# A change to a kernel

A Trainium2 kernel in Tile for eight cores. Each change is traced through the code before it is run; then its result is given, and at the end why.

## The inputs

From the reference program:

~~~python
D_MODEL = 1024
BATCH = 1
SEQ = 256
DEPTH = 2
N_MOD = 6
CONV_CH = 512
CONV_WIDTH = 31
N_HEADS = 8
HEAD_DIM = 64
ATTN_W = N_HEADS * HEAD_DIM
IDX_HEADS = 8
IDX_DIM = 32
TOPK_MAX = 256
Q_BLOCK = 128
ROPE_THETA = 10000.0
INDEX_SCALE = (IDX_DIM ** -0.5) * (IDX_HEADS ** -0.5)
N_BRANCH = 2
N_GROUPS = 4
EXPERTS_PER_GROUP = 8
N_EXPERTS = N_GROUPS * EXPERTS_PER_GROUP
TOP_K_INNER = 2
D_EXPERT = 256
EPS = 1e-6
IN_SIZES = (CONV_CH, CONV_CH, ATTN_W, HEAD_DIM, HEAD_DIM, IDX_HEADS * IDX_DIM, IDX_DIM, IDX_HEADS, N_BRANCH * D_MODEL)
N_IN = 2 * CONV_CH + ATTN_W + 2 * HEAD_DIM + IDX_HEADS * IDX_DIM + IDX_DIM + IDX_HEADS + N_BRANCH * D_MODEL
kernel_name = "hybrid_conformer_dsa_hmoe_adaln"
_drawn_inputs = setup_float32
def setup_float32(seed: int = 0) -> dict:
    key = jax.random.key(0)
    ks = jax.random.split(key, 32)
    f32 = jnp.float32
    def nrm(k, shape, scale):
        return jax.random.normal(k, shape, f32) * scale
    D = D_MODEL
    return {
        "x": nrm(ks[0], (BATCH, SEQ, D), 1.0),
        "c": nrm(ks[1], (BATCH, D), 1.0),
        "w_ada": nrm(ks[2], (DEPTH, D, N_MOD * D), 0.5 * D ** -0.5),
        "b_ada": nrm(ks[3], (DEPTH, N_MOD * D), 0.02),
        "g_norm1": 1.0 + nrm(ks[4], (DEPTH, D), 0.02),
        "w_in": nrm(ks[5], (DEPTH, D, N_IN), D ** -0.5),
        "q_norm_g": 1.0 + nrm(ks[6], (DEPTH, HEAD_DIM), 0.02),
        "k_norm_g": 1.0 + nrm(ks[7], (DEPTH, HEAD_DIM), 0.02),
        "conv_w": nrm(ks[8], (DEPTH, CONV_WIDTH, CONV_CH), CONV_WIDTH ** -0.5),
        "conv_b": nrm(ks[9], (DEPTH, CONV_CH), 0.02),
        "conv_ln_g": 1.0 + nrm(ks[10], (DEPTH, CONV_CH), 0.02),
        "conv_ln_b": nrm(ks[11], (DEPTH, CONV_CH), 0.02),
        "w_conv_out": nrm(ks[12], (DEPTH, CONV_CH, D), CONV_CH ** -0.5),
        "b_conv_out": nrm(ks[13], (DEPTH, D), 0.02),
        "w_attn_out": nrm(ks[14], (DEPTH, ATTN_W, D), ATTN_W ** -0.5),
        "w_out": nrm(ks[15], (DEPTH, D, D), D ** -0.5),
        "g_norm2": 1.0 + nrm(ks[16], (DEPTH, D), 0.02),
        "w_group": nrm(ks[17], (DEPTH, D, N_GROUPS), D ** -0.5),
        "b_group": nrm(ks[18], (DEPTH, N_GROUPS), 0.01),
        "w_router": nrm(ks[19], (DEPTH, D, N_EXPERTS), D ** -0.5),
        "b_router": nrm(ks[20], (DEPTH, N_EXPERTS), 0.01),
        "w_gate": nrm(ks[21], (DEPTH, N_EXPERTS, D, D_EXPERT), D ** -0.5),
        "w_up": nrm(ks[22], (DEPTH, N_EXPERTS, D, D_EXPERT), D ** -0.5),
        "w_down": nrm(ks[23], (DEPTH, N_EXPERTS, D_EXPERT, D), D_EXPERT ** -0.5),
    }
def setup_float32(seed=0):
    import zlib
    import numpy as np
    out = dict(_drawn_inputs(seed))
    spreads = {}
    factors = {'g_norm1': 5.105,
     'q_norm_g': 8.0,
     'k_norm_g': 8.0,
     'conv_b': 6.818,
     'conv_ln_g': 5.895,
     'conv_ln_b': 8.0,
     'b_conv_out': 8.0,
     'g_norm2': 3.167,
     'b_group': 8.0,
     'b_router': 6.659}
    for name, (base, spread) in spreads.items():
        noise = np.random.default_rng([zlib.crc32(name.encode()), seed]).standard_normal(out[name].shape)
        drawn = base * np.exp(spread * noise) if base else spread * noise
        out[name] = __import__('jax').numpy.asarray(drawn.astype(out[name].dtype))
    for name, factor in factors.items():
        out[name] = (out[name] * factor).astype(out[name].dtype)
    return out
def setup_inputs():
    return {k: jnp.asarray(v).astype(jnp.bfloat16) for k, v in setup_float32(0).items()}
~~~

## The kernel

This version passes the check below. Parts that the changes do not touch are left out, as marked.

~~~python
import numpy as np
import concourse.bass as bass
from concourse import mybir
F32 = mybir.dt.float32
BF = mybir.dt.bfloat16
F16 = mybir.dt.float16
I32 = mybir.dt.int32
AF = mybir.ActivationFunctionType
ALU = mybir.AluOpType
AX = mybir.AxisListType
G8 = [list(range(8))]
ALL = ("core_a", "core_b", "hbm")
BIG = 1e30
REPL = -3e38
EPS = 1e-6
CAP = 48
def input_shard_spec():
    return {
        "x": (None, ALL, None),
        "w_ada": (None, None, ALL),
        "b_ada": (None, ALL),
        "conv_w": (None, None, ALL),
# ... lines 23 to 30 left out
def _tables():
    def rope(dim):
        inv = (np.float32(10000.0) ** (-np.arange(0, dim, 2, dtype=np.float32) / np.float32(dim))).astype(np.float32)
        ang = np.arange(256, dtype=np.float32)[:, None] * inv[None, :]
        c, s = np.cos(ang).astype(np.float32).T, np.sin(ang).astype(np.float32).T
        rep = 128 // dim
        return np.tile(np.concatenate([c, c], 0), (rep, 1)), np.tile(np.concatenate([s, s], 0), (rep, 1))
    def perm(dim):
        m = np.zeros((128, 128), np.float32)
        h = dim // 2
        for b in range(0, 128, dim):
            for i in range(h):
                m[b + i + h, b + i] = -1.0
                m[b + i, b + i + h] = 1.0
        return m
# ... lines 46 to 48 left out
    ident = np.eye(128, dtype=np.float32)
# ... lines 50 to 55 left out
    dup32[:32, 128:] = np.tile(perm32[:32, :32], (1, 4))
    dup64 = np.zeros((128, 256), np.float32)
    dup64[:64, :128] = np.tile(np.eye(64), (1, 2))
    dup64[:64, 128:] = np.tile(perm64[:64, :64], (1, 2))
# ... lines 60 to 71 left out
    iota = np.tile(np.concatenate([np.arange(1, CAP + 1), -np.ones(64 - CAP)]).astype(np.float32), (128, 1))
# ... lines 73 to 75 left out
def kernel(tc, ins, outs):
    nc = tc.nc
    V, S, PE, GP, SP = nc.vector, nc.scalar, nc.tensor, nc.gpsimd, nc.sync
# ... lines 79 to 84 left out
    with ExitStack() as es:
# ... lines 86 to 90 left out
        psy = es.enter_context(tc.psum_pool(name="psy", bufs=1))
        es.enter_context(tc.manual_schedule(engines={mybir.EngineType.PE, mybir.EngineType.SP, mybir.EngineType.DVE, mybir.EngineType.Activation, mybir.EngineType.Pool}))
        class Act:
            keep = {"x", "qb", "vt", "tg", "mc", "maddb", "ho", "h2", "iqb", "kia", "pT", "P", "G", "gt", "cmt", "selp", "hg", "Yh", "h2g0", "h2g1", "cmh", "cslot", "ys", "sq", "xA", "rd", "rs", "rsy", "t2", "t3"}
            def tile(self, shape, dt, name=None, tag=None, bufs=None):
                n = int(np.prod(shape[1:])) * (4 if dt == F32 else 2)
                if tag is None or tag in self.keep or n < 128:
                    return pool_a.tile(shape, dt, name=name, tag=tag or name, bufs=bufs or 1)
                cls, nb = (("r1k", 8) if n <= 1024 else ("r2k", 5) if n <= 2048 else ("r4k", 3) if n <= 4096 else ("r8k", 2))
                return pool_a.tile(shape, dt, name=name, tag=cls, bufs=nb)
        pool_a = act
        act = Act()
        def pt(shape, dt=F32, name="pst"):
            return ps.tile(shape, dt, name=name, tag="ps")
        def warm(n):
            t = pt([128, 2, 128], name="warm")
            for _ in range(n):
                PE.matmul(t[:], lhsT=identb, rhs=identb.unsqueeze(1).broadcast_to([128, 2, 128]), start=True, stop=True)
        after = [None]
        def ld(out, in_):
            d = SP.dma_start(out=out, in_=in_)
            if after[0] is not None:
                tc.add_manual_dep(d.ins, after[0].ins.name, mybir.DependencyInfo(mybir.DependencyClass.Sync, mybir.DependencyReason.DATA), reason="load window")
            return d
        crow = cst.tile([8, 128], BF, name="crow")
        S.dma_start(out=crow[:], in_=ins["c"][0, :].rearrange("(r p) -> r p", p=128))
        cb = cst.tile([128, cb_np.shape[1]], BF, name="cb")
# ... lines 118 to 123 left out
        def load_ada(l, pieces=range(4)):
            if l not in w_ada:
                w_ada[l] = wp1.tile([128, 8, 768], BF, name="w_ada", tag="w_ada")
            for hh in pieces:
                ld(w_ada[l][:, 2 * hh:2 * hh + 2, :], ins["w_ada"][l, 256 * hh:256 * hh + 256, :].rearrange("(c p) n -> p c n", p=128))
        xrow = cst.tile([32, 1024], BF, name="xrow", tag="xrow")
        rows1 = cst.tile([48, 128], BF, name="rows1")
        rows2 = cst.tile([94, 128], BF, name="rows2")
# ... lines 132 to 145 left out
        cf = cst.tile([128, cf_np.shape[1]], F32, name="cf")
        idf = cst.tile([128, 128], F32, name="idf")
        V.tensor_copy(out=idf[:], in_=identb)
        id2 = cst.tile([128, 64], BF, name="id2")
        V.tensor_tensor(out=id2[:], in0=cb[:, 0:64], in1=cb[:, 64:128], op=ALU.add)
        ident = idf[:]
# ... lines 152 to 156 left out
        own = cst.tile([128, 4, 32], F32, name="own")
        onesb = cst.tile([1, 256], BF, name="onesb")
        V.memset(onesb[:], 1.0)
        onesD = cst.tile([128, 128], F32, name="onesD")
        V.memset(onesD[:], 1.0 / 1024)
        eps0 = cst.tile([32, 2], F32, name="eps0")
        V.memset(eps0[:], 0.0)
        V.memset(eps0[:, 1:2], EPS)
        onesS = cst.tile([128, 2], F32, name="onesS")
# ... lines 166 to 168 left out
        ones1 = cst.tile([128, 1], F32, name="ones1")
        V.memset(ones1[:], 1.0)
        onesh = cst.tile([128, 1], F16, name="onesh")
        V.memset(onesh[:], 1.0)
        ones64 = cst.tile([64, 128], F32, name="ones64")
        V.memset(ones64[:], 1.0 / 64)
        epst = cst.tile([128, 1], F32, name="epst")
        V.memset(epst[:], EPS)
        eps64 = cst.tile([128, 1], F32, name="eps64")
        V.memset(eps64[:], 64 * EPS)
        mhalf = cst.tile([128, 2], F32, name="mhalf")
        V.memset(mhalf[:], -0.5)
        dume = cst.tile([1, 1], F32, name="dume")
        hhs = []
        for e in range(4):
            t = cst.tile([128, 2, 2, 64], F16, name=f"hh{e}")
            GP.memset(t[:], 0.0)
            hhs.append(t)
        W = {}
        wi = ins["w_in"]
        def kc(ap):
            return ap.rearrange("(c p) n -> p c n", p=128)
        def load_w1(l, a=0, b=4):
            if a == 0:
                W[l] = dict(qkvi=wp1.tile([128, 8, 936], BF, name="w_qkvi", tag="w_qkvi"))
            qkvi = W[l]["qkvi"]
            ld(qkvi[:, 2 * a:2 * b, 512:936], kc(wi[l, 256 * a:256 * b, 1536:1960]))
        def load_q(l, a, b):
            ld(W[l]["qkvi"][:, 2 * a:2 * b, 0:512], kc(wi[l, 256 * a:256 * b, 1024:1536]))
        def load_ab(l):
            ab = wp1.tile([128, 8, 2, 64], BF, name="w_ab", tag="w_ab")
            ld(ab[:, :, 0, :], kc(wi[l, :, bass.ds(pid * 64, 64)]))
            ld(ab[:, :, 1, :], kc(wi[l, :, bass.ds(pid * 64 + 512, 64)]))
            W[l].update(ab=ab)
        def load_w2(l):
            gt = wp1.tile([128, 8, 2, 128], BF, name="w_gt", tag="w_gt")
            ld(gt[:, :, 0, :], kc(wi[l, :, bass.ds(pid * 128 + 1960, 128)]))
            ld(gt[:, :, 1, :], kc(wi[l, :, bass.ds(pid * 128 + 2984, 128)]))
            co = wp1.tile([128, 8, 128], BF, name="w_co", tag="w_co")
            for v in range(2):
                ld(co[64 * v:64 * v + 64], ins["w_conv_out"][l, :, :].rearrange("(b p) n -> p b n", p=64))
            ao = wp1.tile([128, 4, 128], BF, name="w_ao", tag="w_ao")
            ld(ao[:], kc(ins["w_attn_out"][l, :, :]))
            W[l].update(gt=gt, co=co, ao=ao)
        def load_rt(l):
            rt = wp1.tile([128, 8, 36], BF, name="w_rt", tag="w_rt")
            ld(rt[:, :, 0:4], kc(ins["w_group"][l, :, :]))
            ld(rt[:, :, 4:36], kc(ins["w_router"][l, :, :]))
            W[l].update(rt=rt)
        def load_w3(l, pieces=range(4)):
            if "wo" not in W[l]:
                W[l]["wo"] = wp1.tile([128, 8, 1024], BF, name="w_o", tag="w_o")
            wo = W[l]["wo"]
            for hh in pieces:
                ld(wo[:, 2 * hh:2 * hh + 2, :], kc(ins["w_out"][l, 256 * hh:256 * hh + 256, :]))
        def load_g(l, e):
            g = moe.tile([128, 8, 256], BF, name="w_g", tag="w_g")
            ld(g[:], ins["w_gate"][l, e, :, :].rearrange("(c p) n -> p c n", p=128))
            exq[(l, e)] = [g]
        def load_u(l, e):
            u = moe.tile([128, 8, 256], BF, name="w_u", tag="w_u")
            ld(u[:], ins["w_up"][l, e, :, :].rearrange("(c p) n -> p c n", p=128))
            exq[(l, e)].append(u)
        def load_gu(l, e):
            load_g(l, e)
            load_u(l, e)
        def load_d(l, e):
            d = moe.tile([128, 2, 1024], BF, name="w_d", tag="w_d")
            ld(d[:], ins["w_down"][l, e, :, :].rearrange("(c p) n -> p c n", p=128))
            exq[(l, e)].append(d)
        def load_e(l, e):
            load_gu(l, e)
            load_d(l, e)
        def xchg(out, in_, kind, pat):
            with tc.collective(replica_groups=G8, shared_outs=[out[:]], sems=1) as cc:
                (recv,) = cc.sems
                n = cc.remote_dma_broadcast_einops(out[:], in_[:], remote_sem=recv, **{kind: pat})
                return cc.wait_inc(recv, n, acquire=[out[:]])
        def rsq(dst, src, eps=epst, exp_next=False):
            y0 = act.tile(list(dst.shape), F32, name="rsy", tag="rsy")
            S.activation(y0[:], src[:], AF.Sqrt, bias=eps[:dst.shape[0]])
            if exp_next:
                S.activation(dume[:], epst[0:1], AF.Exp)
            V.reciprocal(out=dst[:], in_=y0[:])
        def split(hi, lo, src):
            V.tensor_copy(out=hi, in_=src)
            V.tensor_tensor(out=lo, in0=src, in1=hi, op=ALU.subtract)
        def transposed(rows, n, nm):
            p = pt([128, n])
            PE.matmul(p[:], lhsT=rows[:], rhs=identb[0:n, 0:n], start=True, stop=True)
            col = cst.tile([128, n], F32, name=nm)
            V.tensor_copy(out=col[:], in_=p[:])
            return col
        ccol = transposed(crow, 8, "ccol")[:]
        th = act.tile([128, 8], F32, name="c_th")
        S.activation(th[:], ccol, AF.Tanh, scale=0.5)
        sc = act.tile([128, 8], F32, name="c_s")
        V.scalar_tensor_tensor(out=sc[:], in0=th[:], scalar=1.0, in1=ccol, op0=ALU.add, op1=ALU.mult)
        sc2 = act.tile([128, 8], F32, name="c_s2")
        V.tensor_scalar(out=sc2[:], in0=sc[:], scalar1=0.5, scalar2=None, op0=ALU.mult)
        chl = cst.tile([128, 8, 2], F16, name="chl")
# ... lines 270 to 273 left out
        def ada_mm(l, hooks=()):
            pm = pt([128, 6, 4, 2])
            for hf in range(4):
                if hf < len(hooks):
                    hooks[hf]()
                for m in range(6):
                    for k in range(2):
                        PE.matmul(pm[:, m, hf, :], lhsT=w_ada[l][:, 2 * hf + k, 128 * m:128 * m + 128], rhs=chl[:, 2 * hf + k, :], start=k == 0, stop=k == 1)
            ada_p[l] = pm
        def ada_fin(l):
            pm = ada_p[l]
            mo = cst.tile([128, 6], F32, name=f"modo{l}")
            d = V.tensor_reduce(out=mo[:], in_=pm[:].rearrange("p m a b -> p m (a b)"), axis=AX.X, op=ALU.add)
            mo2 = cst.tile([128, 6], F32, name=f"modp{l}")
            V.tensor_tensor(out=mo2[:], in0=mo[:], in1=bacol[l], op=ALU.add)
            ma = cst.tile([128, 8, 6], F32, name=f"moda{l}")
            moda[l] = ma[:].rearrange("p r i -> p (r i)")
            ada_t[l] = (ma, mo2)
            return d
        def ada_use(l, parts=(0, 1)):
            m = moda[l]
            for i, (j, g) in enumerate(((8, g1col[l]), (32, g2col[l]))):
                if i not in parts:
                    continue
                A = cst.tile([128, 8], F32, name=f"A{l}{i}")
# ... lines 299 to 302 left out
            hg = cst.tile([128, 8], F32, name=f"hg{l}")
            V.tensor_scalar(out=hg[:], in0=m[:, 16:24], scalar1=0.5, scalar2=None, op0=ALU.mult)
            hgate[l] = hg
        cau = cst.tile([32, 256], F32, name="cau", tag="cau")
        caub = cst.tile([32, 256], BF, name="caub")
        brow = cst.tile([1, 2, 64 + 128 + 36], BF, name="brow")
        col2b = cst.tile([128, 62], BF, name="col2b")
        lnh = cst.tile([64, 32], F32, name="lnh")
        dgs = {}
        def build_dg(i, a=0, b=31):
            if a == 0:
                dgs[i] = wp1.tile([128, 31, 64], BF, name="dg", tag="dg")
            GP.tensor_tensor(out=dgs[i][:, a:b], in0=id2[:].unsqueeze(1).broadcast_to([128, b - a, 64]),
                             in1=col2b[:, 31 * i + a:31 * i + b].unsqueeze(2).broadcast_to([128, b - a, 64]), op=ALU.mult)
        def norm_stats(x):
            sq = act.tile([128, 8, 32], F32, name="sq", tag="sq")
            S.activation(sq[:], x[:], AF.Square)
            return sq
        def norm_sum(sq):
            rd = act.tile([128, 32], F32, name="rd", tag="rd")
            V.tensor_reduce(out=rd[:], in_=sq[:].rearrange("p c t -> p t c"), axis=AX.X, op=ALU.add)
            pr = pt([128, 32])
            PE.matmul(pr[:], lhsT=onesD[:], rhs=rd[:], start=True, stop=True)
            return pr
        def norm_scale(x, l, i):
            xA = act.tile([128, 8, 32], F32, name="xA", tag="xA")
            V.tensor_tensor(out=xA[:], in0=x[:], in1=modA[(l, i)][:].unsqueeze(2).broadcast_to([128, 8, 32]), op=ALU.mult)
            return xA
        def norm_apply(xA, rs, l, i, nm, ax=1):
            t2 = act.tile([128, 8, 32], F32, name="t2", tag="t2")
            V.tensor_tensor(out=t2[:], in0=xA[:], in1=rs[:].unsqueeze(ax).broadcast_to([128, 8, 32]), op=ALU.mult)
            ho = act.tile([128, 2, 8, 32], F16, name=nm, tag=nm)
            shb = moda[l][:, 24 * i:24 * i + 8].unsqueeze(2).broadcast_to([128, 8, 32])
            V.tensor_tensor(out=ho[:, 0], in0=t2[:], in1=shb, op=ALU.add)
            t3 = act.tile([128, 8, 32], F32, name="t3", tag="t3")
            V.tensor_tensor(out=t3[:], in0=t2[:], in1=shb, op=ALU.add)
            V.tensor_tensor(out=ho[:, 1], in0=t3[:], in1=ho[:, 0], op=ALU.subtract)
            return ho
        def norm_h(x, l, i, nm):
            sq = norm_stats(x)
            xA = norm_scale(x, l, i)
            pr = norm_sum(sq)
            rs = act.tile([128, 32], F32, name="rs", tag="rs")
            rsq(rs, pr, exp_next=i == 1)
            warm(13 if i == 0 else 14)
            return norm_apply(xA, rs, l, i, nm)
# ... lines 349 to 351 left out
        x = act.tile([128, 8, 32], F32, name="x", tag="x", bufs=2)
        V.tensor_copy(out=x[:], in_=px[:])
        rs0 = act.tile([128, 32], F32, name="rs", tag="rs")
        sq0 = norm_stats(x)
        def stats0():
            rsq(rs0, norm_sum(sq0))
        col1 = cst.tile([128, 48], F32, name="col1")
        def cols0():
            p = pt([128, 48])
            PE.matmul(p[:], lhsT=rows1[:], rhs=identb[0:48, 0:48], start=True, stop=True)
            V.tensor_copy(out=col1[:], in_=p[:])
# ... lines 363 to 369 left out
        after[0] = ada_fin(0)
# ... lines 371 to 374 left out
        cfb = wp1.tile([128, cf_np.shape[1]], BF, name="cfb", tag="w_o")
# ... lines 376 to 378 left out
        ld(cb[:, 128:], cb_d[:, 128:])
        ld(cau[:], cau_d[bass.ds(pid, 1), :, :].rearrange("o q s -> (o q) s"))
        ld(brow[:, :, 0:64], ins["conv_b"][:, :].unsqueeze(0))
        ld(brow[:, :, 64:192], ins["b_conv_out"][:, :].unsqueeze(0))
        ld(brow[:, :, 192:196], ins["b_group"][:, :].unsqueeze(0))
        ld(brow[:, :, 196:228], ins["b_router"][:, :].unsqueeze(0))
        V.tensor_scalar(out=col2b[:], in0=p2[:, 32:94], scalar1=0.5, scalar2=None, op0=ALU.mult)
        V.tensor_scalar(out=lnh[:], in0=p2[0:64, 0:32], scalar1=0.5, scalar2=None, op0=ALU.mult)
        xr = act.tile([128, 8, 32], F32, name="xA", tag="xA")
        V.tensor_tensor(out=xr[:], in0=x[:], in1=rs0[:].unsqueeze(1).broadcast_to([128, 8, 32]), op=ALU.mult)
        ctq, ctk = [], []
        def build_ct(l):
            for lst, nm, j in ((ctk, "ctk", 46), (ctq, "ctq", 44)):
                ct = cst.tile([128, 2, 32], F32, name=f"{nm}{l}")
                GP.tensor_scalar(out=ct[:], in0=own[:, 0:2, :], scalar1=col1[:, j + l:j + l + 1], scalar2=None, op0=ALU.mult)
                lst.append(ct)
# ... lines 395 to 402 left out
        for l in range(2):
# ... lines 404 to 406 left out
            hah = act.tile([128, 8, 8, 32], F16, name="hah", tag="hah")
            hal = act.tile([128, 8, 8, 32], F16, name="hal", tag="hal")
            kia = act.tile([128, 8, 2, 32], F32, name="kia", tag="kia")
            vt = act.tile([128, 2, 64], F32, name="vt", tag="vt")
            blk1 = tc.collective(replica_groups=G8, shared_outs=[hah[:], kia[:], hal[:], vt[:]], sems=4)
            cc1 = blk1.__enter__()
            nh = cc1.remote_dma_broadcast_einops(hah[:], ho[:, 0], remote_sem=cc1.sems[3], repeat="R p c t -> S p R c t")
            if l == 0:
                build_dg(0, 16, 31)
            KV = [(k, v) for v in range(2) for k in range(8)]
            HA = (hah, hal)
            def comb(p, shape, nm):
                t = act.tile(shape, F32, name=nm, tag=nm)
                pat = "p m v t -> p m t v" if len(shape) == 3 else "p v t -> p t v"
                V.tensor_reduce(out=t[:], in_=p[:].rearrange(pat), axis=AX.X, op=ALU.add)
                return t
            def mm_own(dst, c0, n):
                for k in range(8):
                    PE.matmul(dst, lhsT=w["qkvi"][:, k, c0:c0 + n], rhs=ho[:, :, k, :], start=k == 0, stop=k == 7)
# ... lines 426 to 429 left out
            kvs = act.tile([128, 2, 32], F32, name="kvs", tag="kvs")
            kv0 = comb(pkv, [128, 32], "kv0")
            ks = act.tile([64, 32], F32, name="ks", tag="ks")
            S.activation(ks[:], kv0[0:64], AF.Square)
            kc2 = act.tile([64, 2, 32], F32, name="kc2", tag="kc2")
            V.tensor_tensor(out=kc2[:], in0=kv0[0:64].unsqueeze(1).broadcast_to([64, 2, 32]), in1=ctk[l][0:64], op=ALU.mult)
            ikw = comb(pikw, [40, 32], "ikw")
            ic = act.tile([32, 2, 32], F32, name="ic", tag="ic")
# ... lines 438 to 449 left out
            mm_own(piq[:, 1], 768, 128)
            cc1.wait_inc(cc1.sems[3], nh, acquire=[hah[:]])
            pab = psy.tile([128, 256], F32, name="pab", tag="yp0")
            def ab(v, a=0, b=8):
                for k in range(a, b):
                    PE.matmul(pab[:], lhsT=w["ab"][:, k].rearrange("p a n -> p (a n)"), rhs=HA[v][:, :, k, :], start=(k, v) == (0, 0), stop=(k, v) == (7, 1))
            if l == 0:
                warm(1)
            else:
                ab(0)
            psc = psy.tile([32, 256], F32, name="psc", tag="yp1")
            if l == 0:
                PE.matmul(psc[:], lhsT=ident[0:32, 0:32], rhs=cau[:], start=True, stop=False)
            kr = act.tile([128, 32], F32, name="kr", tag="kr")
# ... lines 464 to 466 left out
            iq0 = comb(piq, [128, 2, 32], "iq0")
            nk = cc1.remote_dma_broadcast_einops(kia[:], kvs[:], remote_sem=cc1.sems[0], repeat="R p f t -> S p R f t")
            nl = cc1.remote_dma_broadcast_einops(hal[:], ho[:, 1], remote_sem=cc1.sems[1], repeat="R p c t -> S p R c t")
            iqc = act.tile([128, 2, 2, 32], F32, name="iqc", tag="iqc")
            for i in range(2):
                V.tensor_tensor(out=iqc[:, i], in0=iq0[:], in1=own[:, 2 + i, :].unsqueeze(1).broadcast_to([128, 2, 32]), op=ALU.mult)
            iwm = act.tile([40, 4, 32], F32, name="iwm", tag="iwm")
            V.tensor_tensor(out=iwm[32:40], in0=ikw[32:40].unsqueeze(1).broadcast_to([8, 4, 32]), in1=hj.unsqueeze(2).broadcast_to([8, 4, 32]), op=ALU.mult)
            piqr = pt([128, 2, 32])
            for i, pm_ in enumerate((ident, perm32)):
                PE.matmul(piqr[:], lhsT=pm_, rhs=iqc[:, i], start=i == 0, stop=i == 1)
            piw = pt([128, 2])
            PE.matmul(piw[:], lhsT=iwm[32:40].rearrange("p j q -> p (j q)"), rhs=ht, start=True, stop=True)
            if l == 0:
                ab(0)
            else:
                PE.matmul(psc[:], lhsT=ident[0:32, 0:32], rhs=cau[:], start=True, stop=False)
            iqb = act.tile([128, 2, 4, 32], F32, name="iqb", tag="iqb")
# ... lines 485 to 491 left out
            else:
# ... lines 493 to 495 left out
                gcol = cst.tile([128, 1], F32, name="gcol")
                SP.dma_start(out=gcol[:], in_=moda[1][:, bass.ds(pid + 40, 1)])
            iw = act.tile([128, 2], F32, name="iw", tag="iw")
            V.tensor_copy(out=iw[:], in_=piw[:])
            selw = act.tile([128, 2, 32], F32, name="selw", tag="selw")
            for t in range(2):
                V.tensor_scalar(out=selw[:, t], in0=selj, scalar1=iw[:, t:t + 1], scalar2=None, op0=ALU.mult)
            gh = act.tile([128, 286], F16, name="gh", tag="gh")
            GP.memset(gh[:, 0:30], 0.0)
            if l == 0:
                build_ct(1)
            rel = act.tile([128, 2, 256], F32, name="rel", tag="rel")
            cc1.wait_inc(cc1.sems[0], nk, acquire=[kia[:]])
            prl = [pt([128, 256]) for t in range(2)]
            for t in range(2):
# ... lines 511 to 513 left out
            for t in range(2):
                PE.matmul(psc[:], lhsT=selw[:, t], rhs=rel[:, t, :], start=False, stop=t == 1)
            cc1.wait_inc(cc1.sems[1], nl, acquire=[hal[:]])
            ab(1)
            pvo = pt([32, 64])
            PE.matmul(pvo[:], lhsT=kv0[64:128], rhs=ident[64:128, 64:128], start=True, stop=True)
            tb = act.tile([64, 256], F32, name="tb", tag="tb")
            S.activation(tb[:], pab[64:128, :], AF.Tanh, scale=0.5)
            vo = act.tile([32, 64], F32, name="vo", tag="vo")
            S.copy(vo[:], pvo[:])
            nv = cc1.remote_dma_broadcast_einops(vt[:], vo[:], remote_sem=cc1.sems[2], repeat="R (p u) d -> S (R p) u d", sizes=dict(u=2))
            cc1.wait_inc(cc1.sems[2], nv, acquire=[vt[:]])
            blk1.__exit__(None, None, None)
            glu = act.tile([64, 256], F32, name="glu", tag="glu")
            def do_glu():
                V.scalar_tensor_tensor(out=glu[:], in0=tb[:], scalar=1.0, in1=pab[0:64, :], op0=ALU.add, op1=ALU.mult)
                S.copy(gh[0:64, 30:286], glu[:])
            if l == 0:
                GP.tensor_copy(out=caub[:], in_=cau[:])
            wk = act.tile([32, 256], F32, name="wk", tag="wk")
            def topk(it, mid=None):
                m8 = act.tile([32, 8], F32, name="m8", tag="m8", bufs=2)
                src = psc if it == 0 else wk
                V.max(out=m8[:], in_=src[:])
                if mid is not None:
                    mid()
                V.match_replace(out=wk[:], in_to_replace=m8[:], in_values=src[:], imm_value=REPL)
            pg = psy.tile([128, 2, 256], F32, name="pg", tag="yp2")
            tg = act.tile([128, 2, 256], F32, name="tg", tag="tg")
            gmm = [(g, k, v) for g in range(2) for k, v in KV]
            def gates(n):
                for _ in range(n):
                    g, k, v = gmm.pop(0)
                    PE.matmul(pg[:, g, :], lhsT=w["gt"][:, k, g, :], rhs=HA[v][:, :, k, :], start=(k, v) == (0, 0), stop=(k, v) == (7, 1))
            for it in range(2):
                topk(it)
            do_glu()
            topk(2)
            V.tensor_tensor(out=gh[64:128, 30:286], in0=glu[:], in1=gh[0:64, 30:286], op=ALU.subtract)
            for it in range(3, 8):
                topk(it)
            if l == 0:
                warm(8)
            pq = psy.tile([128, 4, 2, 32], F32, name="pq", tag="yp3")
            for m in range(4):
                mm_own(pq[:, m], 128 * m, 128)
            ql = act.tile([128, 2, 4, 32], F32, name="ql", tag="ql")
            for v in range(2):
                S.copy(ql[:, v], pq[:, :, v])
            q0 = act.tile([128, 4, 32], F32, name="q0", tag="q0")
            GP.tensor_tensor(out=q0[:], in0=ql[:, 0], in1=ql[:, 1], op=ALU.add)
            qc = act.tile([128, 2, 4, 32], F32, name="qc", tag="qc")
            for i in range(2):
                GP.tensor_tensor(out=qc[:, i], in0=q0[:], in1=ctq[l][:, i].unsqueeze(1).broadcast_to([128, 4, 32]), op=ALU.mult)
            qsb = act.tile([128, 4, 2, 32], F32, name="qsb", tag="qsb")
            for e in range(2):
                S.activation(qsb[:, :, e], q0[:], AF.Square, scale=mask2[:, e:e + 1])
            maddb = act.tile([32, 256], BF, name="maddb", tag="maddb")
            V.tensor_scalar(out=maddb[:], in0=wk[:], scalar1=REPL, scalar2=-BIG, op0=ALU.not_equal, op1=ALU.mult)
            pc = pt([64, 256])
            PE.matmul(pc[:], lhsT=brow[:, l, 0:64], rhs=onesb[:], start=True, stop=False)
            if l == 1:
                warm(6)
            def conv(a, b):
                for i in range(a, b):
                    PE.matmul(pc[:], lhsT=dgs[l][:, i, :], rhs=gh[:, i:i + 256], start=False, stop=i == 30)
            conv(0, 16)
            pqr = pt([128, 4, 32])
            for i, pm_ in enumerate((ident, perm64)):
                PE.matmul(pqr[:], lhsT=pm_, rhs=qc[:, i], start=i == 0, stop=i == 1)
            pqn = pt([128, 2])
            for t in range(2):
                PE.matmul(pqn[:, t:t + 1], lhsT=qsb[:, 2 * t:2 * t + 2].rearrange("p a e q -> p (a e q)"), rhs=ones1[:], start=True, stop=True)
            qb = act.tile([128, 4, 2, 32], F32, name="qb", tag="qb")
            for e in range(2):
                S.activation(qb[:, :, e, :], pqr[:], AF.Copy, scale=mask2[:, e:e + 1])
            qn = act.tile([128, 2], F32, name="qn", tag="qn")
            S.activation(qn[:], pqn[:], AF.Identity, bias=eps64[:])
            qsc = act.tile([128, 2], F32, name="qsc", tag="qsc")
            GP.tensor_tensor(out=qsc[:], in0=qn[:], in1=mhalf[:], op=ALU.pow)
            nqsc = act.tile([128, 2], F32, name="nqsc", tag="nqsc")
            GP.tensor_scalar(out=nqsc[:], in0=qsc[:], scalar1=-1.0, scalar2=None, op0=ALU.mult)
            conv(16, 31)
            cy = act.tile([64, 256], F32, name="cy", tag="cy")
            S.copy(cy[:], pc[:])
            cas = act.tile([128, 8, 32], F32, name="cas", tag="cas")
            ca = cas[0:64]
            cza = pool_a.tile([128, 8, 8, 32], F16, name="cza", tag="r8k", bufs=2)
            oa = act.tile([128, 8, 2, 4, 32], F16, name="oa", tag="oa")
            blk3 = tc.collective(replica_groups=G8, shared_outs=[ca, oa[:], cza[:]], sems=3)
            cc3 = blk3.__enter__()
            n = cc3.remote_dma_broadcast_einops(ca, cy[:], remote_sem=cc3.sems[2], rearrange="R p (S t) -> S p R t")
            wca = cc3.wait_inc(cc3.sems[2], n, acquire=[ca])
            after[0] = wca
            if l == 0:
# ... lines 609 to 612 left out
            pS = [psy.tile([128, 256], F32, name=f"pS{t}", tag=f"yp{t}") for t in range(2)]
            for t in range(2):
                PE.matmul(pS[t][:], lhsT=qb[:, 2 * t:2 * t + 2].rearrange("p a e q -> p (a e q)"), rhs=kia[:, :, 0, :], start=True, stop=False)
                PE.matmul(pS[t][:], lhsT=rep, rhs=caub[:], start=False, stop=False)
                PE.matmul(pS[t][:], lhsT=rep, rhs=maddb[:], start=False, stop=True)
            gates(2)
            S.activation(cas[64:128], ca, AF.Square)
            P = act.tile([128, 2, 256], F32, name="P", tag="P")
            sm = act.tile([128, 2], F32, name="sm", tag="sm")
            dgi = act.tile([128, 2, 128], F32, name="dgi", tag="dgi")
            for t in range(2):
                mx = act.tile([128, 1], F32, name="mx", tag="mx", bufs=2)
                V.tensor_reduce(out=mx[:], in_=pS[t][:], axis=AX.X, op=ALU.max)
                nm = act.tile([128, 1], F32, name="nmx", tag="nmx", bufs=2)
# ... lines 627 to 631 left out
            mus = act.tile([32, 2], F32, name="mus", tag="mus")
            mu2 = act.tile([32, 1], F32, name="mu2", tag="mu2")
            V.tensor_tensor(out=mus[:], in0=pst[:], in1=eps0[:], op=ALU.add)
            GP.tensor_tensor(out=mu2[:], in0=mus[:, 0:1], in1=mus[:, 0:1], op=ALU.mult)
            GP.tensor_tensor(out=mu2[:], in0=mus[:, 1:2], in1=mu2[:], op=ALU.subtract)
            GP.tensor_tensor(out=mus[:, 1:2], in0=mu2[:], in1=mhalf[0:32, 0:1], op=ALU.pow)
            pbc = [pt([64, 32]) for _ in range(2)]
            gates(3)
            PE.matmul(pbc[0][:], lhsT=mus[:, 0:1].broadcast_to([32, 64]), rhs=ident[0:32, 0:32], start=True, stop=True)
            gates(4)
            for t in range(2):
                ri = act.tile([128, 1], F32, name="ri", tag="ri", bufs=2)
                V.reciprocal(out=ri[:], in_=sm[:, t:t + 1])
                V.tensor_scalar(out=dgi[:, t, :], in0=ident, scalar1=ri[:], scalar2=None, op0=ALU.mult)
            xc = act.tile([64, 8, 32], F32, name="xc", tag="xc")
            V.tensor_tensor(out=xc[:], in0=ca, in1=pbc[0][:].unsqueeze(1).broadcast_to([64, 8, 32]), op=ALU.subtract)
            V.tensor_tensor(out=xc[:], in0=xc[:], in1=lnh[:, 8 * l:8 * l + 8].unsqueeze(2).broadcast_to([64, 8, 32]), op=ALU.mult)
            pT = act.tile([128, 2, 256], F32, name="pT", tag="pT")
            pp = [pt([128, 256]) for _ in range(2)]
            for t in range(2):
                for u in range(2):
                    PE.matmul(pp[u][:, 128 * t:128 * t + 128], lhsT=P[:, t, u::2], rhs=dgi[:, t, :], start=True, stop=True)
            PE.matmul(pbc[1][:], lhsT=mus[:, 1:2].broadcast_to([32, 64]), rhs=ident[0:32, 0:32], start=True, stop=True)
            V.tensor_copy(out=pT[:, 0, :], in_=pp[0][:])
            S.copy(pT[:, 1, :], pp[1][:])
            xg = act.tile([64, 8, 32], F32, name="xg", tag="xg")
            V.tensor_tensor(out=xg[:], in0=xc[:], in1=pbc[1][:].unsqueeze(1).broadcast_to([64, 8, 32]), op=ALU.mult)
            xn = act.tile([64, 8, 32], F32, name="xn", tag="xn")
            V.tensor_tensor(out=xn[:], in0=xg[:], in1=lnh[:, 16 + 8 * l:24 + 8 * l].unsqueeze(2).broadcast_to([64, 8, 32]), op=ALU.add)
            xt = act.tile([64, 8, 32], F32, name="xt", tag="xt")
# ... lines 662 to 669 left out
            oh_ = act.tile([128, 2, 4, 32], F16, name="oh_", tag="oh_")
            split(oh_[:, 0], oh_[:, 1], po[:])
            cz = act.tile([64, 8, 32], F32, name="cz", tag="cz")
            V.scalar_tensor_tensor(out=cz[:], in0=xt[:], scalar=1.0, in1=xn[:], op0=ALU.add, op1=ALU.mult)
            czh = act.tile([128, 8, 32], F16, name="czh", tag="czh")
            S.copy(czh[0:64], cz[:])
            V.tensor_tensor(out=czh[64:128], in0=cz[:], in1=czh[0:64], op=ALU.subtract)
            n = cc3.remote_dma_broadcast_einops(oa[:], oh_[:], remote_sem=cc3.sems[0], repeat="R p v h q -> S p R v h q")
            n = cc3.remote_dma_broadcast_einops(cza[:], czh[:], remote_sem=cc3.sems[1], repeat="R p b t -> S p R b t")
            cc3.wait_inc(cc3.sems[0], n, acquire=[oa[:]])
            wcz = cc3.wait_inc(cc3.sems[1], n, acquire=[cza[:]])
            blk3.__exit__(None, None, None)
            after[0] = wcz
# ... lines 683 to 689 left out
            dum = act.tile([1, 1], F32, name="dum", tag="dum")
# ... lines 691 to 696 left out
            mc = act.tile([128, 256], F32, name="mc", tag="mc")
            V.scalar_tensor_tensor(out=mc[:], in0=tg[:, 1, :], scalar=1.0, in1=pya[:], op0=ALU.add, op1=ALU.mult)
            pyc = psy.tile([128, 256], F32, name="pyc", tag="yp3")
            PE.matmul(pyc[:], lhsT=brow[:, l, 64:192], rhs=onesb[:], start=True, stop=False)
            for b in range(8):
                PE.matmul(pyc[:], lhsT=w["co"][:, b, :], rhs=cza[:, :, b, :], start=False, stop=b == 7)
            ma = act.tile([128, 256], F32, name="ma", tag="ma")
            V.scalar_tensor_tensor(out=ma[:], in0=tg[:, 0, :], scalar=1.0, in1=pyc[:], op0=ALU.add, op1=ALU.mult)
            V.tensor_tensor(out=ma[:], in0=ma[:], in1=mc[:], op=ALU.add)
            mh = act.tile([128, 8, 2, 32], F16, name="mh", tag="mh")
            mav = ma[:].rearrange("p (s t) -> p s t", t=32)
            split(mh[:, :, 0, :], mh[:, :, 1, :], mav)
            mo = act.tile([128, 8, 2, 32], F16, name="mo", tag="mo")
# ... lines 710 to 719 left out
            x1 = act.tile([128, 8, 32], F32, name="x1", tag="x", bufs=2)
            for hf in range(2):
# ... lines 722 to 726 left out
                dx = act.tile([128, 4, 32], F32, name="dx", tag="dx", bufs=2)
# ... lines 728 to 732 left out
            NV = 2 if l == 0 else 1
            h2t = act.tile([32, NV, 1024], F16, name="h2t", tag="h2t")
            pht = [psy.tile([32, 4, 128], F32, name=f"pht{i}", tag=f"yp{i}") for i in range(2 * NV)]
            def transp(i):
                for c in range(4):
                    PE.matmul(pht[i][:, c], lhsT=h2[:, i // 2, 4 * (i % 2) + c, :], rhs=identb, start=True, stop=True)
            def evac_t(i, eng):
                dst = h2t[:, i // 2, 512 * (i % 2):512 * (i % 2) + 512]
                src = pht[i][:].rearrange("p c f -> p (c f)")
                if eng == "a":
                    S.copy(dst, src)
                else:
                    V.tensor_copy(out=dst, in_=src)
# ... lines 746 to 748 left out
            for k, v in KV:
                PE.matmul(pr[:], lhsT=h2[:, v, k, :], rhs=w["rt"][:, k, :], start=(k, v) == (0, 0), stop=False)
            PE.matmul(pr[:], lhsT=onesb[:, 0:32], rhs=brow[:, l, 192:228], start=False, stop=True)
            evac_t(0, "a")
            evac_t(1, "v")
# ... lines 754 to 758 left out
            if l == 1:
                x1t = act.tile([32, 1024], F32, name="x1t", tag="x1t")
                x1s = cst.tile([128, 2, 128], F32, name="x1s", tag="xrow")
                px1 = [psy.tile([32, 4, 128], F32, name=f"px1{i}", tag=f"yp{2 + i}") for i in range(2)]
# ... lines 763 to 766 left out
                g2s = cst.tile([128, 128], F32, name="g2s", tag="cau")
            gm = act.tile([32, 1], F32, name="gm", tag="gm")
            V.tensor_reduce(out=gm[:], in_=pr[:, 0:4], axis=AX.X, op=ALU.max)
            goh = act.tile([32, 4], F32, name="goh", tag="goh")
            V.tensor_scalar(out=goh[:], in0=pr[:, 0:4], scalar1=gm[:], scalar2=None, op0=ALU.is_equal)
            em = act.tile([32, 4, 8], F32, name="em", tag="em")
            V.tensor_tensor(out=em[:], in0=pr[:, 4:36].rearrange("p (g e) -> p g e", e=8), in1=goh[:].unsqueeze(2).broadcast_to([32, 4, 8]), op=ALU.mult)
            ei = act.tile([32, 8], F32, name="ei", tag="ei")
            V.tensor_reduce(out=ei[:], in_=em[:].rearrange("p g e -> p e g"), axis=AX.X, op=ALU.add)
            t8 = act.tile([32, 8], F32, name="t8", tag="t8")
            V.max(out=t8[:], in_=ei[:])
            sel = act.tile([32, 4, 8], F16, name="sel", tag="sel")
            V.scalar_tensor_tensor(out=sel[:], in0=ei[:].unsqueeze(1).broadcast_to([32, 4, 8]), scalar=t8[:, 1:2], in1=goh[:].unsqueeze(2).broadcast_to([32, 4, 8]), op0=ALU.is_ge, op1=ALU.mult)
            nt = act.tile([32, 2], F32, name="nt", tag="nt")
            V.tensor_scalar(out=nt[:, 0:1], in0=t8[:, 0:1], scalar1=-1.0, scalar2=None, op0=ALU.mult)
            V.tensor_scalar(out=nt[:, 1:2], in0=gm[:], scalar1=-1.0, scalar2=None, op0=ALU.mult)
            ee = act.tile([32, 8], F32, name="ee", tag="ee")
            S.activation(ee[:], ei[:], AF.Exp, bias=nt[:, 0:1])
            ge = act.tile([32, 4], F32, name="ge", tag="ge")
            gs = act.tile([32, 1], F32, name="gs", tag="gs")
# ... lines 787 to 791 left out
            e2 = act.tile([32, 8], F32, name="e2", tag="e2")
            es_ = act.tile([32, 1], F32, name="es_", tag="es_")
            V.scalar_tensor_tensor(out=e2[:], in0=ei[:], scalar=t8[:, 1:2], in1=ee[:], op0=ALU.is_ge, op1=ALU.mult, accum_out=es_[:])
            den = act.tile([32, 1], F32, name="den", tag="den")
            dgate = V.tensor_tensor(out=den[:], in0=es_[:], in1=gs[:], op=ALU.mult)
            rden = act.tile([32, 1], F32, name="rden", tag="rden")
            V.reciprocal(out=rden[:], in_=den[:])
            cm = act.tile([32, 4, 8], F32, name="cm", tag="cm")
            V.scalar_tensor_tensor(out=cm[:], in0=e2[:].unsqueeze(1).broadcast_to([32, 4, 8]), scalar=rden[:], in1=goh[:].unsqueeze(2).broadcast_to([32, 4, 8]), op0=ALU.mult, op1=ALU.mult)
            selp = act.tile([128, 3, 4], F16, name="selp", tag="selp")
            GP.memset(selp[:, 0], 0.0)
            cmt = act.tile([128, 2, 4], F32, name="cmt", tag="cmt")
# ... lines 804 to 807 left out
            h2g = [act.tile([128, 2, 1024], F16, name=f"h2g{v}", tag=f"h2g{v}") for v in range(NV)]
            with tc.collective(replica_groups=G8, shared_outs=[cmt[:], selp[:]] + [t[:] for t in h2g] + ([x1s[:]] if l == 1 else ax), sems=2 + NV + 1) as cc:
# ... lines 810 to 816 left out
                else:
                    na = cc.remote_dma_broadcast_einops(ada_t[1][0][:], ada_t[1][1][:], remote_sem=cc.sems[4], repeat="R p f -> S p R f")
                cc.wait_inc(cc.sems[1], n1, acquire=[selp[:]])
                for v in range(NV):
                    wh2 = cc.wait_inc(cc.sems[2 + v], n, acquire=[h2g[v][:]])
                cc.wait_inc(cc.sems[0], n0, acquire=[cmt[:]])
                if l == 1:
                    cc.wait_inc(cc.sems[3], nx, acquire=[x1s[:]])
                else:
                    cc.wait_inc(cc.sems[4], na, acquire=[ada_t[1][0][:]])
            after[0] = dgate
            if l == 0:
# ... lines 829 to 852 left out
            pm = act.tile([128, 2, 4], F32, name="pm", tag="pm")
            V.scalar_tensor_tensor(out=pm[:], in0=pps[:], scalar=1.0, in1=selp[:, 1:3], op0=ALU.add, op1=ALU.mult)
            warm(4)
            cmh = act.tile([128, 2, 2, 4], F16, name="cmh", tag="cmh")
            cnt = act.tile([1, 1], I32, name="cnt", tag="cnt")
            PDT = F32 if l == 0 else BF
            yo = act.tile([128, 2, 8, 4, 32] if l == 0 else [128, 2, 8, 128], PDT, name="yo", tag="yo")
            G = act.tile([128, 2, 2, 2, 64], F16, name="G", tag="G")
            gt = act.tile([128, 2, 256], F16, name="gt", tag="gt")
            cslot = act.tile([128, 2], F32, name="cslot", tag="cslot")
            g2c = moda[l][:, 40:48]
            def onehot(pr):
                V.tensor_tensor(out=G[:, pr], in0=iota.unsqueeze(1).unsqueeze(1).broadcast_to([128, 2, 2, 64]),
                                in1=pm[:, :, 2 * pr:2 * pr + 2].unsqueeze(3).broadcast_to([128, 2, 2, 64]), op=ALU.is_equal)
            def gather(pr):
                hg = act.tile([128, NV, 8, 2, CAP], F16, name="hg", tag="hg")
                for v in range(NV):
                    for hf in range(2):
                        pgh = psy.tile([128, 4, 2, CAP], F32, name="pgh", tag=f"yp{2 * v + hf}")
# ... lines 872 to 894 left out
            def up(e, hg):
                wg, wu, wd = exq[(l, e)]
                pgu = pt([128, 2, 2, CAP])
                IM = [(i, m) for i in range(2) for m in range(2)]
# ... lines 899 to 905 left out
                tgt = act.tile([128, 2, CAP], F32, name="tgt", tag="tgt")
                S.activation(tgt[:], pgu[:, 0], AF.Tanh, scale=0.5)
                sg = act.tile([128, 2, CAP], F32, name="sg", tag="sg")
# ... lines 909 to 911 left out
                if NV == 2:
                    hd = act.tile([128, 2, CAP], F32, name="hd", tag="hd")
                    V.tensor_tensor(out=hd[:], in0=sg[:], in1=pgu[:, 1], op=ALU.mult)
                    V.tensor_tensor(out=hh[:, 1, :, 0:CAP], in0=hd[:], in1=hh[:, 0, :, 0:CAP], op=ALU.subtract)
            def down(pr):
                Y = [psy.tile([128, 512], F32, name=f"Y{i}", tag=f"yp{2 * pr + i}") for i in range(2)]
                for i in range(2):
                    for v in range(NV):
                        for k in range(2):
                            for j in range(2):
                                PE.matmul(Y[i][64 * j:64 * j + 64], lhsT=hhs[2 * pr + j][:, v, k], rhs=exq[(l, 2 * pr + j)][2][:, k, 512 * i:512 * i + 512],
                                          start=(k, v) == (0, 0), stop=(k, v) == (1, NV - 1), skip_group_check=True)
                return Y
            def evac_Y(pr, Y):
                Yh = act.tile([128, NV, 1024], F16, name="Yh", tag="Yh")
                for i in range(2):
                    fs = slice(512 * i, 512 * i + 512)
                    if NV == 1 and i == 1:
                        V.tensor_scalar(out=Yh[:, 0, fs], in0=Y[i][:], scalar1=cslot[:, pr:pr + 1], scalar2=None, op0=ALU.mult)
                    else:
                        S.activation(Yh[:, 0, fs], Y[i][:], AF.Copy, scale=cslot[:, pr:pr + 1])
                    if NV == 2:
                        V.scalar_tensor_tensor(out=Yh[:, 1, fs], in0=Y[i][:], scalar=cslot[:, pr:pr + 1], in1=Yh[:, 0, fs], op0=ALU.mult, op1=ALU.subtract)
                return Yh
            def scatter(pr, Yh, py, i, vs=None):
                if l == 1:
                    u, fh = i // 2, i % 2
                    PE.matmul(py[i][:].rearrange("p c t -> p (c t)"), lhsT=gt[:, pr, 128 * u:128 * u + 128], rhs=Yh[:, 0, 512 * fh:512 * fh + 512], start=pr == 0, stop=pr == 1)
                    return
                for c in range(2):
                    for v in vs or range(NV):
                        f = 128 * (2 * i + c)
                        PE.matmul(py[i][:, c], lhsT=Yh[:, v, f:f + 128], rhs=gt[:, pr], start=(pr, v, c) == (0, 0, 0), stop=(pr, v) == (1, NV - 1), skip_group_check=True)
            def gated(i, c0, n, dst, src, eng):
                if eng == "v":
                    V.tensor_tensor(out=dst, in0=src, in1=g2c[:, 2 * i + c0:2 * i + c0 + n].unsqueeze(1).unsqueeze(3).broadcast_to([128, 8, n, 32]), op=ALU.mult)
                else:
                    for c in range(n):
                        S.activation(dst[:, :, c], src[:, :, c], AF.Copy, scale=g2c[:, 2 * i + c:2 * i + c + 1])
            def dt(shape, i=0):
                return pt(shape) if l == 0 else psy.tile(shape, F32, name="dt", tag=f"yp{2 + i}")
            def dense():
                buf = wp1.tile([128, NV, 10, 256], F16, name="hT", tag="w_o")
# ... lines 955 to 961 left out
                pyd = py if l == 1 else [psy.tile([128, 2, 256], F32, name="pyd", tag=f"yp{i}") for i in range(4)]
                for e in range(4):
# ... lines 964 to 967 left out
                    cbs = act.tile([128, 256], F32, name="cbs", tag="cbs")
# ... lines 969 to 975 left out
                    tgd = act.tile([128, 2, 256], F32, name="tgd", tag="tgd")
# ... lines 977 to 1001 left out
            ET = mybir.EngineType
            def overflow():
                rv = nc.values_load(cnt[:], engines=[ET.PE, ET.DVE, ET.Activation], min_val=0, max_val=256)
                with tc.If(rv > CAP, preferred_fallthrough_block=False):
                    dense()
# ... lines 1007 to 1017 left out
            Y = down(0)
            Yh = evac_Y(0, Y)
            py = []
            for i in range(4):
                py.append(psy.tile([128, 2, 256], F32, name="py", tag=f"yp{i}") if i < 2 else pt([128, 2, 256]))
# ... lines 1023 to 1026 left out
            Y = down(1)
# ... lines 1028 to 1030 left out
            if l == 1:
                yi = act.tile([128, 2, 8, 4, 32] if l == 0 else [128, 2, 8, 128], PDT, name="yi", tag="yi")
                if l == 0:
                    so = [yi[:]]
                else:
                    xa = wp1.tile([128, 2, 8, 128], BF, name="xa", tag="w_ada")
# ... lines 1037 to 1040 left out
                    def __enter__(self):
                        return cc_
                    def __exit__(self, *a):
                        return col.__exit__(*a)
# ... lines 1045 to 1064 left out
            yi = act.tile([128, 2, 8, 4, 32] if l == 0 else [128, 2, 8, 128], PDT, name="yi", tag="yi")
            if l == 0:
                so = [yi[:]]
            else:
                xa = wp1.tile([128, 2, 8, 128], BF, name="xa", tag="w_ada")
# ... lines 1070 to 1073 left out
                def __enter__(self):
                    return cc_
                def __exit__(self, *a):
                    return col.__exit__(*a)
# ... lines 1078 to 1082 left out
            with blk as cc:
                for i in range(2):
                    n = cc.remote_dma_broadcast_einops(yi[:, i], yo[:, i], remote_sem=cc.sems[i], rearrange="R p S c t -> S p R c t")
                for i in range(2):
                    wyi = cc.wait_inc(cc.sems[i], n, acquire=[yi[:, i]])
            after[0] = wyi
            x = act.tile([128, 8, 32], F32, name="x2", tag="x", bufs=2)
            for i in range(2):
                ys = act.tile([128, 4, 32], F32, name="ys", tag="ys")
                V.tensor_reduce(out=ys[:].rearrange("p c t -> p (c t)"), in_=yi[:, i].rearrange("p r c t -> p (c t) r"), axis=AX.X, op=ALU.add)
                V.tensor_tensor(out=x[:, 4 * i:4 * i + 4], in0=x1[:, 4 * i:4 * i + 4], in1=ys[:], op=ALU.add)
        xo = act.tile([128, 2, 128], BF, name="xo")
        with blk as cc:
            for u in range(2):
                n = cc.remote_dma_broadcast_einops(yi[:, u], yo[:, u], remote_sem=cc.sems[u], rearrange="R p S f -> S p R f")
            for u in range(2):
                cc.wait_inc(cc.sems[u], n, acquire=[yi[:, u]])
                pf = pt([128, 128])
                for r in range(8):
                    PE.matmul(pf[:], lhsT=identb, rhs=yi[:, u, r], start=r == 0, stop=r == 7)
                t = act.tile([128, 128], F32, name="yt", tag="yt")
# ... lines 1104 to 1106 left out
            for u in range(2):
                cc.wait_inc(cc.sems[2 + u], n2, acquire=[xa[:, u]])
        for u in range(2):
            SP.dma_start(out=outs[0][0, :, :].rearrange("(p u) f -> u p f", u=2)[u], in_=xa[:, u].rearrange("p r f -> p (r f)"))
~~~

## The check

Each version is built for the chip and then run in the instruction-level simulator with its race detector on. The run must end, and the outputs must be finite and agree with the reference within bounds. A version can fail by a data race, a semaphore race, a deadlock, NaN or inf, wrong values, a read of memory that it has not written, or a refusal by the build. The simulator fills memory that was never written with NaN and refuses most reads of bytes that still belong to an earlier tile. Tile gives a tile its slot at its first write; tiles of one tag take their slots in the order in which the code first writes them, while other ready work may be reordered; a deadlock over slots is found when the kernel is built. The race detector takes semaphore waits and drains, with what follows from them, as order. Queue order serves between TensorE's matmuls and transposes, except in the row-tile case below; on another engine it does not order a compute instruction's write after an earlier compute instruction's read, whatever the distance. It also counts as data races, when nothing orders them, two engines on one PSUM bank and 32-partition quadrant, reads included; two matmuls from different row tiles of one tiling mode into one bank and quadrant; and two Pool instructions in which different Q7 cores both read or both write the same 16 partitions, the cores being counted from each operand's start partition. A wait on an engine's compute instruction covers its earlier compute instructions. Most reads of SBUF or PSUM bytes last written under another tensor's name are refused, padding included.

## Change 1, to the kernel above

~~~diff
--- before.py
+++ after.py
@@ -453,13 +453,13 @@
             def ab(v, a=0, b=8):
                 for k in range(a, b):
                     PE.matmul(pab[:], lhsT=w["ab"][:, k].rearrange("p a n -> p (a n)"), rhs=HA[v][:, :, k, :], start=(k, v) == (0, 0), stop=(k, v) == (7, 1))
+            psc = psy.tile([32, 256], F32, name="psc", tag="yp1")
+            if l == 0:
+                PE.matmul(psc[:], lhsT=ident[0:32, 0:32], rhs=cau[:], start=True, stop=False)
             if l == 0:
                 warm(1)
             else:
-                ab(0)
-            psc = psy.tile([32, 256], F32, name="psc", tag="yp1")
-            if l == 0:
-                PE.matmul(psc[:], lhsT=ident[0:32, 0:32], rhs=cau[:], start=True, stop=False)
+                ab(0, 0, 2)
             kr = act.tile([128, 32], F32, name="kr", tag="kr")
             rsq(kr, pkn)
             V.tensor_copy(out=kvs[:, 1], in_=pik[:])
@@ -480,7 +480,7 @@
             if l == 0:
                 ab(0)
             else:
-                PE.matmul(psc[:], lhsT=ident[0:32, 0:32], rhs=cau[:], start=True, stop=False)
+                ab(0, 2, 8)
             iqb = act.tile([128, 2, 4, 32], F32, name="iqb", tag="iqb")
             for t in range(2):
                 after[0] = V.tensor_tensor(out=iqb[:, t], in0=piqr[:, t].unsqueeze(1).broadcast_to([128, 4, 32]), in1=mask4.unsqueeze(2).broadcast_to([128, 4, 32]), op=ALU.mult)
@@ -511,10 +511,10 @@
                 PE.matmul(prl[t][:], lhsT=iqb[:, t].rearrange("p j q -> p (j q)"), rhs=kia[:, :, 1, :], start=True, stop=True)
             S.activation(rel[:, 0, :], prl[0][:], AF.Relu)
             V.tensor_scalar(out=rel[:, 1, :], in0=prl[1][:], scalar1=0.0, scalar2=None, op0=ALU.max)
+            cc1.wait_inc(cc1.sems[1], nl, acquire=[hal[:]])
+            ab(1)
             for t in range(2):
                 PE.matmul(psc[:], lhsT=selw[:, t], rhs=rel[:, t, :], start=False, stop=t == 1)
-            cc1.wait_inc(cc1.sems[1], nl, acquire=[hal[:]])
-            ab(1)
             pvo = pt([32, 64])
             PE.matmul(pvo[:], lhsT=kv0[64:128], rhs=ident[64:128, 64:128], start=True, stop=True)
             tb = act.tile([64, 256], F32, name="tb", tag="tb")
@@ -545,12 +545,11 @@
                 for _ in range(n):
                     g, k, v = gmm.pop(0)
                     PE.matmul(pg[:, g, :], lhsT=w["gt"][:, k, g, :], rhs=HA[v][:, :, k, :], start=(k, v) == (0, 0), stop=(k, v) == (7, 1))
-            for it in range(2):
-                topk(it)
+            def gh_lo():
+                V.tensor_tensor(out=gh[64:128, 30:286], in0=glu[:], in1=gh[0:64, 30:286], op=ALU.subtract)
             do_glu()
-            topk(2)
-            V.tensor_tensor(out=gh[64:128, 30:286], in0=glu[:], in1=gh[0:64, 30:286], op=ALU.subtract)
-            for it in range(3, 8):
+            topk(0, gh_lo)
+            for it in range(1, 8):
                 topk(it)
             if l == 0:
                 warm(8)
~~~

### Trace

1. The diff in order.
 - Hunk 1: `psc` (tag yp1, `[32, 256]` F32) and its `if l == 0` seed matmul move ahead of `warm(1)`/`ab`. The layer-1 `ab(0)` becomes `ab(0, 0, 2)`.
 - Hunk 2: in the second `else:` branch the layer-1 seed matmul `PE.matmul(psc[:], ..., rhs=cau[:], start=True, stop=False)` gives way to `ab(0, 2, 8)`.
 - Hunk 3: the `hal` wait on `cc1.sems[1]` and `ab(1)` go ahead of the two `selw` matmuls into `psc`.
 - Hunk 4: `do_glu()` comes before all top-k rounds. The `gh[64:128, 30:286]` subtraction becomes `gh_lo`, passed as `mid` to `topk(0, gh_lo)`. Rounds 1 to 7 follow.

2. Hunk 1 and `pab` (yp0). Is the accumulation over k and v still complete? In layer 1, `ab(0, 0, 2)` issues k=0,1 with `start` true only at (0, 0). `ab(0, 2, 8)` issues k=2..7, and `ab(1)` issues k=0..7 with v=1, with `stop` at (7, 1). That makes 16 matmuls, one start and one stop. In layer 0, `ab(0)` then `ab(1)` gives the same 16. Other matmuls in between go to `ps` tiles, and two live tiles do not share a bank, so no other `first_mm` clears the bits of `pab`. The split is sound.

3. Hunk 1, layer 0 seed. `ident[0:32, 0:32]` with `cau` writes all 256 columns on partitions 0-31 with start=True. `cau` was loaded before the loop by `ld(cau[:], ...)`, and Tile puts the wait on the matmul. Issuing it before `warm(1)` only moves it earlier. Layer 0 thus opens the group, and the two `selw` matmuls add to it, the last with `stop=t == 1`.

4. Hunks 1 and 2, layer 1 seed. Which line starts `psc` when l is 1? The moved seed stands under `if l == 0:`, so the trip l=1 skips it. The former line for l=1 was the `else:` in hunk 2, and that now reads `ab(0, 2, 8)`. What remains for `psc` in layer 1 is `PE.matmul(psc[:], lhsT=selw[:, t], rhs=rel[:, t, :], start=False, stop=t == 1)` for t=0 and t=1. Both have start=False. The omitted lines 485 to 495 are unchanged by the diff, and in the passing version the one printed seed stood before them; a second seed there would have been a duplicate of the mask. No printed line starts the group.

5. What lies in yp1 at that point? The last yp1 tile in layer 0 on the ordinary path is `py[1]`: for i < 2, `psy.tile([128, 2, 256], F32, name="py", tag=f"yp{i}")`. Its scatter matmuls have start at `(pr, v, c) == (0, 0, 0)` and cover c=0 and c=1, so all 512 columns on all four quadrants are written. By the Trainium skill's PSUM page, those writes leave the written bits set, VectorE and ScalarE reads do not change them, and a matmul without `first_mm` adds where the bit is set. The first `selw` matmul therefore adds the layer-1 index scores to old expert outputs on partitions 0-31, columns 0-255.

6. Consequence for the values. There are two errors in `psc`: the causal mask `cau` is missing and `py[1]` sums are added. `topk` runs 8 rounds of 8, so each row marks 64 of 256 keys from these sums with REPL. `maddb` then gives -BIG to every key not marked. The attention scores still get `caub` through `rep`, so future keys remain masked, but for early query rows the 64 marked keys are largely future ones, and causal keys that should be kept get -1e30. A row with no marked causal key has all its entries near -1e30 or below. Rows with a few survivors lose most of their attention.

7. Could the stale bank be refused instead of summed? Those bytes were last written under `py`, and the add takes them in; whether the simulator counts the add inside a matmul as a read of another tile's bytes is not stated. The check says that it follows the written-bits, which describes an add of what is there. After the matmul the bytes are written under `psc`, so `V.max` reads its own tile's data. The contents were written, so NaN from unwritten memory does not arise. A refusal remains possible as the second reading.

8. Slot order. `psc` in layer 1 now gets its slot at the first `selw` matmul, later than before. `pS[1]`, the next yp1 tile, is written after the top-k, and `py[1]` has its readers in layer 0. The order of first writes within the tag is unchanged, so no slot cycle forms.

9. Hunk 3. The wait on `cc1.sems[1]` precedes `ab(1)` as its data needs, and every core's send of `hal` is issued before the `kia` wait, so no core waits on something behind its own wait. Placing it before the `selw` matmuls only delays `psc`. `pab` reaches its stop before `tb` reads `pab[64:128]`.

10. Hunk 4. `do_glu` reads `tb` and `pab[0:64]` on VectorE, writes `glu`, and ScalarE copies it to `gh[0:64, 30:286]`. `gh_lo` runs after `V.max` of round 0 and before `match_replace`; it reads `glu` and `gh[0:64]`, both starting at partition 0, so its two SBUF inputs share a quadrant. Tile makes the subtraction wait for the ScalarE copy. `mid` touches neither `m8` nor `wk`. `gh` is complete before `conv(0, 16)`. VectorE reads `pab` in yp0 and `psc` in yp1, and Tile orders the PE writes before them.

11. Weighing. Hunks 3 and 4 and the `pab` split hold. The certain fault is the missing layer-1 start of `psc`: the causal seed is gone, and old `py[1]` contents are summed into the index scores on every schedule. The forecast is finite, wrong outputs, with a refused stale read as the alternative.

Verdict before the run: it gives wrong values (chance of passing: 4 in 100).

### Result

The version read memory that it had not written, or went out of bounds.

~~~text
concourse.bass_interp.WorkerFailure: Worker process crashed during simulation: 1 (exit code 1), 3 (exit code 1), 4 (exit code 1), 5 (exit code 1), 6 (exit code 1), 7 (exit code 1)
Worker 1 raised RuntimeError: Attempt to read data for psum tensor psc_2303 (id: 121) accessed memory that's potentially conflicting with
- py_1420 (line 1021, id: 71)
(The other workers' errors are in this exception's `raised`, and on stderr.)
~~~

## Trying a fix

Steps 4 and 5 find this fault, and step 7 named the refusal only as a second reading: `psc_2303` is layer 1's `psc`, `py_1420` from line 1021 is layer 0's `py[1]`. A start=True matmul with `cau` is missing; the tested place in the second `else:` branch supplies it and keeps the split `ab`.

~~~diff
--- before.py
+++ after.py
@@ -482,4 +482,5 @@
             else:
                 ab(0, 2, 8)
+                PE.matmul(psc[:], lhsT=ident[0:32, 0:32], rhs=cau[:], start=True, stop=False)
             iqb = act.tile([128, 2, 4, 32], F32, name="iqb", tag="iqb")
             for t in range(2):
~~~

The restored matmul overwrites all 256 columns of `psc` with the mask before the `selw` matmuls add to it, so nothing of `py[1]` is read and both layers open one group. It writes a different tile from `pab`, so the split sum is untouched. What remains is the new VectorE order: `glu` now takes its r1k slot before `wk`, which could in principle upset slot rotation. Eight slots make that unlikely, and the version should pass. Chance of passing: 88 in 100.

The patched version passed the check.

The run confirms that one layer-1 `start=True` matmul clears the refusal, and that the forecast's new order of `glu` and `wk` in r1k builds. It does not show that each hunk is sound alone, and the patched version was not run on a chip. The patch cures the fault and gives up nothing but the replacement of that seed line: the split `ab` and hunks 3 and 4 stay. Step 7 named the refusal only as a second reading; it did not find it.

## Why change 1 failed

With `start=False` a matmul adds where the written bit is set, and the add needs the old value, which here belongs to a `py` tile. The check refuses most reads of bytes last written under another tensor's name. `V.max` is not the refused read: it comes after the `selw` matmuls, which would by then have written those bytes under `psc`. The message itself names no instruction.

The deciding rule comes from the check's statement; the adding is the Trainium skill's PSUM page. Before the change the `else:` seed protected layer 1.

By that page a chip would be harmed: it would add old `py` sums to the index scores without an error (not run).

The trace in hindsight. Steps 2 to 5 reach the cause; step 7, and step 11 that rests on it, went wrong. Step 7 said that whether "the simulator counts the add inside a matmul as a read of another tile's bytes is not stated". The check states that "Most reads of SBUF or PSUM bytes last written under another tensor's name are refused", and an add onto a set bit needs the old value. Step 7 took it that following the written-bits means the old contents are summed without an ownership test. It also credits the check with saying that it follows the written-bits; the check as printed does not mention them. Putting `start=False` beside `py`'s tag `yp{i}` and that sentence gives the refusal before any top-k round. Step 6's wrong selection is what a chip would likely suffer, but the simulator does not get that far. The deciding steps 2 to 5 hold, and the patched version passed with the hunks of steps 9 and 10 in place. No second fault showed.

To carry over. When a change moves, replaces or puts under a condition a `start=True` matmul of a PSUM group, check on every loop trip that one start remains before the first `start=False` matmul. If none does, the reused bank's written bits are set and nothing has written those bytes under the group's own tile, this check refuses the add as a read of the earlier tile, ahead of any wrong value.
